# A change to a kernel

A Trainium2 kernel in raw Bass. Each change is traced through the code before it is run; then its result is given, and at the end why.

## The inputs

From the reference program:

~~~python
D_MODEL = 1024
BATCH = 1
SEQ = 2048
DEPTH = 1
CHUNK = 64
POOL_WIDTH = D_MODEL // 2
N_POOL_GROUPS = 4
POOL_GROUP = POOL_WIDTH // N_POOL_GROUPS
POOL_WINDOWS = (2, 4, 8, 16)
CONV_WIDTH = D_MODEL // 2
CONV_K = 3
N_BRANCHES = 2
N_EXPERTS = 64
TOP_K = 8
EXPERT_HIDDEN = 256
SHARED_HIDDEN = 256
ROUTED_SCALE = 2.5
ROW_BLOCK = 128
EPS = 1e-6
IN_COLS = POOL_WIDTH + 3 * CONV_WIDTH + N_BRANCHES * D_MODEL
kernel_name = "hybrid_pool_shortconv_moe_block"
_drawn_inputs = setup_inputs
def setup_inputs(seed: int = 0) -> dict:
    key = jax.random.key(seed)
    ks = jax.random.split(key, 24)
    f32 = jnp.float32
    nrm = lambda k, shape, fan_in: jax.random.normal(k, shape, f32) * (fan_in ** -0.5)
    d = D_MODEL
    return {
        "x": jax.random.normal(ks[0], (BATCH, SEQ, d), f32),
        "g_mix": 1.0 + 0.05 * jax.random.normal(ks[1], (d,), f32),
        "w_in": nrm(ks[2], (d, IN_COLS), d),
        "b_gate": 0.05 * jax.random.normal(ks[3], (N_BRANCHES * d,), f32),
        "w_pool_group": nrm(ks[4], (N_POOL_GROUPS, POOL_GROUP, POOL_GROUP), POOL_GROUP),
        "pool_scale": 1.0 + 0.1 * jax.random.normal(ks[5], (POOL_WIDTH,), f32),
        "w_pool_out": nrm(ks[6], (POOL_WIDTH, d), POOL_WIDTH),
        "conv_w": nrm(ks[7], (CONV_K, CONV_WIDTH), CONV_K),
        "w_conv_out": nrm(ks[8], (CONV_WIDTH, d), CONV_WIDTH),
        "w_o": nrm(ks[9], (d, d), d),
        "g_ffn": 1.0 + 0.05 * jax.random.normal(ks[10], (d,), f32),
        "w_router": nrm(ks[11], (d, N_EXPERTS), d),
        "router_bias": 0.01 * jax.random.normal(ks[12], (N_EXPERTS,), f32),
        "e_gate": nrm(ks[13], (N_EXPERTS, d, EXPERT_HIDDEN), d),
        "e_up": nrm(ks[14], (N_EXPERTS, d, EXPERT_HIDDEN), d),
        "e_down": nrm(ks[15], (N_EXPERTS, EXPERT_HIDDEN, d), EXPERT_HIDDEN),
        "s_gate": nrm(ks[16], (d, SHARED_HIDDEN), d),
        "s_up": nrm(ks[17], (d, SHARED_HIDDEN), d),
        "s_down": nrm(ks[18], (SHARED_HIDDEN, d), SHARED_HIDDEN),
        "g_final": 1.0 + 0.05 * jax.random.normal(ks[19], (d,), f32),
    }
def setup_inputs(seed=0):
    import zlib
    import numpy as np
    out = dict(_drawn_inputs(seed))
    spreads = {}
    factors = {}
    for name, (base, spread) in spreads.items():
        noise = np.random.default_rng([zlib.crc32(name.encode()), seed]).standard_normal(out[name].shape)
        drawn = base * np.exp(spread * noise) if base else spread * noise
        out[name] = __import__('jax').numpy.asarray(drawn.astype(out[name].dtype))
    for name, factor in factors.items():
        out[name] = (out[name] * factor).astype(out[name].dtype)
    return out
~~~

## The kernel

This version passes the check below. Parts that the changes do not touch are left out, as marked.

~~~python
from contextlib import ExitStack
from typing import NamedTuple
import numpy as np
import concourse.bass as bass
from concourse import mybir
F32 = mybir.dt.float32
F32R = mybir.dt.float32r
BF16 = mybir.dt.bfloat16
I32 = mybir.dt.int32
U32 = mybir.dt.uint32
ALU = mybir.AluOpType
ACT = mybir.ActivationFunctionType
AX = mybir.AxisListType
P = 128
D = 1024
S = 2048
KD = D // P
T = 512
NCH = S // T
TT = T // P
NT = S // P
G = 4
WINDOWS = (2, 4, 8, 16)
HALO = 16
MT = D // P
UNITS = 48
MERGE0, BACK0 = 4 * G, 4 * G + 3 * MT
NE = 64
TOPK = 8
H = 256
# ... lines 31 to 36 stand in the diff
NBT = (NB + P - 1) // P
LINE = 16
Q = 4
DQ = D // Q
TILES = 4
ROWS = S
LISTS = NE + 2
SHARED_LIST = NE + 1
PIECES = 6
class Slots(NamedTuple):
    quarters: object
    token: object
    weight: object
def wait(eng, sem, value):
    if isinstance(value, int) and value <= 0:
        return
    eng.wait_ge(sem, value)
def carry(eng, marks):
    eng.sem_inc(marks[eng.engine.name], 1)
def ds1(i):
    return bass.ds(i, 1)
def inverse_root(nc, pool, dst, src, minus_half):
    nc.gpsimd.tensor_scalar(dst, src, EPS, None, ALU.add)
    pool.drain()
    return nc.gpsimd.tensor_tensor(dst, dst, minus_half[:, :], ALU.pow)
def build(nc, x, units, wgroup, pool_scale, conv_w, b_gate, g_mix, g_ffn, g_final, w_router,
          router_bias, experts, inv_count, ident, tri, iotas, out):
    acc = nc.dram_tensor("acc", [S + P, D], F32, kind="Internal").ap()
    h2_dram = nc.dram_tensor("h2_dram", [S + P, D], F32, kind="Internal").ap()
    acc_odd = nc.dram_tensor("acc_odd", [S + P, D], F32, kind="Internal").ap()
    lists = nc.dram_tensor("lists", [LISTS * ROWS, 2], I32, kind="Internal").ap()
    with ExitStack() as ctx:
        def sem(name):
            return ctx.enter_context(nc.semaphore(name))
        marks = {n: sem(f"mark_{n}") for n in ("Pool", "PE", "DVE", "SP", "Activation")}
        table = ctx.enter_context(nc.sbuf_tensor("table", [1, 2 * NB + 2], I32))
        slots = Slots(ctx.enter_context(nc.sbuf_tensor("slot_quarters", [P, NBT * P, Q], I32)),
                      ctx.enter_context(nc.sbuf_tensor("slot_token", [P, NBT * P], F32)),
                      ctx.enter_context(nc.sbuf_tensor("slot_weight", [P, NBT * P], F32)))
        expert_raw = ctx.enter_context(nc.sbuf_tensor("expert_raw", [P, PIECES, D], F32))
        piece_in = [sem(f"piece_in{p}") for p in range(PIECES)]
        route(nc, sem, marks, table, slots, expert_raw, piece_in, experts, acc, acc_odd, h2_dram, lists, x, units,
              wgroup, pool_scale, conv_w, b_gate, g_mix, g_ffn, w_router, router_bias, inv_count, ident, tri, iotas)
        mixture(nc, sem, marks, table, slots, expert_raw, piece_in, (acc, acc_odd), h2_dram, experts, ident,
                g_final, out)
def route(nc, sem, marks, table, slots, expert_raw, piece_in, experts, acc, acc_odd, h2_dram, lists, x, units,
# ... lines 83 to 88 left out
    with ExitStack() as ctx:
        def sb(name, shape, dt=F32):
            return ctx.enter_context(nc.sbuf_tensor(name, shape, dt))
# ... lines 92 to 97 left out
        gffn = sb("gffn", [P, D])
# ... lines 99 to 107 left out
        raw = sb("raw", [P, 2, D])
# ... lines 109 to 121 left out
        x2 = sb("x2", [P, TT, D])
        h2 = sb("h2", [P, D])
        h2t = sb("h2t", [P, KD, P])
        junk = sb("junk", [P, D], BF16)
        YCOL, YTAIL = TT + 1, TT + 2
        mean = sb("mean", [P, YTAIL + TT])
        rstd = sb("rstd", [P, YTAIL + TT])
        minus_half = sb("minus_half", [P, 1])
# ... lines 130 to 154 left out
        tokid = sb("tokid", [P, NT], I32)
        pay = sb("pay", [P, TOPK, 2], I32)
        dest = sb("dest", [P, TOPK], I32)
        tail_pay = wg[:, 3, 0:2 * TT * TOPK].bitcast(I32).rearrange("p (i k two) -> p i k two", i=TT, two=2)
        tail_dest = wg[:, 3, 2 * TT * TOPK:3 * TT * TOPK].bitcast(I32).rearrange("p (i k) -> p i k", i=TT)
        blank = hot[:, 0:4, :].bitcast(I32).rearrange("p k (b two) -> p (k b) two", two=2)
        shared_list = hot[:, 4, 0:2 * (S // P)].bitcast(I32).rearrange("p (b two) -> p b two", two=2)
        nblk_i = bg[0:NE, 0:1].bitcast(I32)
# ... lines 163 to 168 left out
        end_i = bg[0:NE, 3:4].bitcast(I32)
        odd = bg[0:NE, 4:5]
        spread = h2t[:, KD - Q:KD, :]
        row_i = sb("row_i", [P, NBT], I32)
        block_list = raw[:, 0, 0:NBT * 2 * P].bitcast(I32).rearrange("p (t w) -> p t w", t=NBT)
        block_tok = raw[:, 1, 0:NBT * P].rearrange("p (t w) -> p t w", t=NBT)
        part_i = sb("part_i", [P, 1], I32)
# ... lines 176 to 246 left out
        def first_turned(i, half):
            bank = (proj[half] if i % 2 == 0 else banks[half][:, :])
# ... lines 249 to 257 left out
        def _(sp):
# ... lines 259 to 274 left out
            for dst, src in ((wg, wgroup), (icnt, inv_count), (pscale[:, 0:G], pool_scale), (cw, conv_w),
# ... lines 276 to 278 left out
                sp.dma_start(dst[tuple(slice(None) for _ in src.shape)], src).then_inc(const_in, 16)
            sp.dma_start(ones[:, :], iotas[0, :, 0:P]).then_inc(const_in, 16)
            load_units(0, 2, UNITS)
            with sp.Fori(0, NCH - 1) as b:
# ... lines 283 to 289 left out
                carry(sp, marks)
                sp.wait_ge(y_normed, c * TT)
                carry(sp, marks)
# ... lines 293 to 296 left out
            carry(sp, marks)
            sp.wait_ge(x_in[1], 16 * (NCH * TT // 2 - 1))
            carry(sp, marks)
# ... lines 300 to 306 left out
        def _(pool):
            def x_load(n, s):
                pool.wait_ge(x_turned, n - 1)
                carry(pool, marks)
                pool.dma_start(xin[s][:, :], x_tiles[ds1(n % NT)].rearrange("a p d -> p (a d)")
                               ).then_inc(x_in[s], 16)
            def x_norm(n, col):
                pool.wait_ge(x_mean, n + 1)
                carry(pool, marks)
                inverse_root(nc, pool, rstd[:, col:col + 1], mean[:, col:col + 1], minus_half
                             ).then_inc(x_rstd, 1)
            def y_norm(n, col=YCOL):
                pool.wait_ge(y_mean, n + 1)
                carry(pool, marks)
                inverse_root(nc, pool, rstd[:, col:col + 1], mean[:, col:col + 1],
                             minus_half).then_inc(y_rstd, 1)
            def scatter(n, dest=dest, pay=pay):
                pool.wait_ge(dest_ready, n + 2)
                carry(pool, marks)
# ... lines 326 to 329 left out
            nc.gpsimd.memset(minus_half[:, :], -0.5)
# ... lines 331 to 341 left out
            nc.gpsimd.iota(tokid[:, :], pattern=[[P, NT]], base=0, channel_multiplier=1
                           ).then_inc(rows_made, 1)
            pool.wait_ge(rows_made, 1)
            carry(pool, marks)
# ... lines 346 to 367 left out
            carry(pool, marks)
# ... lines 369 to 382 left out
            def tail_norm(q):
                col = slice(YTAIL + q, YTAIL + q + 1)
                pool.wait_ge(y_eps, q + 1)
                nc.gpsimd.tensor_tensor(rstd[:, col], mean[:, col], minus_half[:, :], ALU.pow).then_inc(y_rstd, 1)
# ... lines 387 to 392 left out
            pool.wait_ge(list_out, 16 * TOPK * NT + 16)
            for s in range(2):
                pool.wait_ge(x_in[s], 16 * (NCH * TT // 2 - 1))
            carry(pool, marks)
            pool.wait_ge(rows_ready, 1)
            carry(pool, marks)
# ... lines 399 to 404 left out
        def _(pe):
            def three(out_, sh, sl, vh, vl, first, last):
                nc.tensor.matmul(out_, sl, vh, start=first, stop=False)
                nc.tensor.matmul(out_, sh, vl, start=False, stop=False)
                return nc.tensor.matmul(out_, sh, vh, start=False, stop=last)
            def unit(u, k, out_):
                pe.wait_ge(unit_ready, u + 1)
                s = k % 2
                for kd in range(KD):
                    last = three(out_, uh[s][:, kd, :], ul[s][:, kd, :], hh[:, kd, :], hl[:, kd, :],
                                 kd == 0, kd == KD - 1)
                last.then_inc(unit_done, 1)
            def group(c, g):
# ... lines 418 to 421 left out
                three(ps_a[:, :], wgh[:, g, :], wgl[:, g, :], ph[:, :], pl[:, :], True, True
# ... lines 423 to 452 left out
            def front(c, before=None):
                u = c * UNITS
                pe.wait_ge(x_split, (c + 1) * TT)
                carry(pe, marks)
# ... lines 457 to 467 left out
                if before is not None:
                    pe.wait_ge(x2_added, c * 8 + 4)
                    carry(pe, marks)
                with pe.Fori(0, MT // 2) as i:
                    for d in range(2):
# ... lines 473 to 489 left out
                        for dst, vh, vl, k0 in ((ps_a, ah, al, 0), (ps_b, bh, bl, G)):
                            for g in range(G):
                                last = three(dst[:, :], uh[s][:, k0 + g, :], ul[s][:, k0 + g, :],
# ... lines 493 to 496 left out
            def back(c):
                u = c * UNITS + BACK0
                with pe.Fori(0, 2) as h:
                    for v in range(4):
# ... lines 501 to 505 left out
                        for i in range(TT):
# ... lines 507 to 510 left out
                            for kk in range(2):
                                kd = 2 * v + kk
                                tok = slice(i * P, (i + 1) * P)
                                last = three(banks[i][:, :], mh[:, kd, tok], ml[:, kd, tok],
                                             vh[:, kk, :], vl[:, kk, :], kd == 0, kd == KD - 1)
# ... lines 516 to 523 left out
            def tail(c):
                n = c * TT
                sums = [proj[0], proj[1], ps_a[:, :], ps_b[:, :]]
                def half(g, parts=range(4)):
                    i, h = TAIL_HALVES[g]
                    for v in parts:
# ... lines 530 to 538 left out
                        for kk in range(2):
                            kd = 2 * v + kk
                            tok = slice(i * P, (i + 1) * P)
                            last = three(sums[g % 4], mh[:, kd, tok], ml[:, kd, tok],
                                         vh[:, kk, :], vl[:, kk, :], kd == 0, kd == KD - 1)
                    if v == 3:
                        last.then_inc(half_done, 1)
                for v in range(4):
                    for g in range(3):
                        half(g, (v,))
                half(3)
                half(4)
                turn_y(n)
                half(5)
                router(n)
                turn_y(n + 1)
                half(6, (0, 1))
                count(n)
                half(6, (2, 3))
                router(n + 1)
                turn_y(n + 2)
                half(7)
# ... lines 561 to 607 left out
            for g in range(Q):
# ... lines 609 to 612 left out
        def _(act):
# ... lines 614 to 626 left out
            def square(src, col, signal):
                act.drain()
                nc.scalar.activation(junk[:, :], src, ACT.Square, scale=float(D) ** -0.5,
                                     accum_out=mean[:, col]).then_inc(signal, 1)
# ... lines 631 to 633 left out
            def y_square(i, added, col=YCOL):
# ... lines 635 to 637 left out
                carry(act, marks)
                square(src, slice(col, col + 1), y_mean)
# ... lines 640 to 652 left out
            def a_high(c, g):
                act.wait_ge(mixed_done, c * G + g + 1)
                copy(ah[:, g, :], ps_a[:, :], scale=pscale[:, g:g + 1]).then_inc(a_hi, 1)
# ... lines 656 to 693 left out
            def back(c):
                base = c * UNITS + BACK0
                with act.Fori(0, 2) as h:
                    for v in range(4):
# ... lines 698 to 700 left out
                        if v % 2 == 0:
# ... lines 702 to 704 left out
                            carry(act, marks)
                            square(xin[1 - s][:, :], bass.ds(h * 2 + s + 1, 1), x_mean)
            act.wait_ge(halo_zero, 1)
            nc.scalar.activation(junk[:, 0:HALO], uhalo[:, 0, :], ACT.Square)
# ... lines 709 to 712 left out
            for i in range(TT):
                act.wait_ge(first_in[i] if i < 2 else res_in, 16)
                carry(act, marks)
                square(x2[:, i, :], slice(i, i + 1), x_mean)
            for i in range(TT):
                act.wait_ge(x_turned, i + 1)
                for half in range(2):
                    last = copy(hh[:, 4 * half:4 * half + 4, i * P:(i + 1) * P], first_turned(i, half))
# ... lines 721 to 728 left out
            carry(act, marks)
            square(xin[0][:, :], slice(TT, TT + 1), x_mean)
# ... lines 731 to 759 left out
            act.wait_ge(h2_out, 16 * NT + 16)
        @block.vector
        def _(dve):
# ... lines 763 to 769 left out
            def x_scale(n, src, s, col):
                dve.wait_ge(x_rstd, n + 1)
                V.scalar_tensor_tensor(out=xin[s][:, :], in0=src, scalar=rstd[:, col],
                                       in1=gmix[:, :], op0=ALU.mult, op1=ALU.mult
# ... lines 774 to 778 left out
            def y_scale(i, n, col=YCOL):
# ... lines 780 to 783 left out
                V.scalar_tensor_tensor(out=h2[:, :], in0=src, scalar=rstd[:, col:col + 1],
                                       in1=gffn[:, :], op0=ALU.mult, op1=ALU.mult
                                       ).then_inc(y_normed, 1)
            def pool_group(c, g):
# ... lines 788 to 790 left out
                while width < w:
                    lo = 2 * width - 1 + (HALO - w)
                    V.tensor_tensor(win[turn][:, lo:], src[:, lo:], src[:, lo - width:HALO + T - width],
                                    ALU.add)
                    dve.drain()
                    src, width, turn = win[turn], 2 * width, 1 - turn
                V.scalar_tensor_tensor(out=pooled[:, :], in0=src[:, HALO:], scalar=1.0 / w,
                                       in1=ubuf[:, HALO:], op0=ALU.mult, op1=ALU.subtract)
                if isinstance(c, int) and c == 0:
                    dve.drain()
                    V.tensor_tensor(src[:, HALO:2 * HALO], src[:, HALO:2 * HALO], icnt[:, g, :], ALU.mult)
# ... lines 802 to 810 left out
            def a_low(c, g):
                dve.wait_ge(a_hi, c * G + g + 1)
                V.scalar_tensor_tensor(out=al[:, g, :], in0=ps_a[:, :], scalar=pscale[:, g:g + 1],
                                       in1=ah[:, g, :], op0=ALU.mult, op1=ALU.subtract
                                       ).then_inc(a_split, 1)
            def conv_cv(c, q):
# ... lines 817 to 819 left out
                V.tensor_tensor(cv[:, 2:], csb[:, :], proj[0], ALU.mult).then_inc(cv_done, 1)
                dve.drain()
                V.tensor_copy(cvhalo[:, q, :], cv[:, T:T + 2])
                V.tensor_scalar(tap, cv[:, 0:T], cw[:, q, 0:1], None, ALU.mult)
                for j in (1, 2):
                    dve.drain()
                    V.scalar_tensor_tensor(out=tap, in0=cv[:, j:j + T], scalar=cw[:, q, j:j + 1],
                                           in1=tap, op0=ALU.mult, op1=ALU.add)
                dve.drain()
            def conv_b(c, q):
                dve.wait_ge(unit_done, c * UNITS + 4 * q + 4)
                V.tensor_tensor(bcv, proj[1], tap, ALU.mult)
# ... lines 832 to 836 left out
            def choose(n, pay=pay, shared=True):
                dve.wait_ge(scored, n + 2)
                V.tensor_tensor(biased[:, :], sc[:, :], rbias[:, :], ALU.add)
# ... lines 840 to 850 left out
                V.tensor_tensor(hotx, hot[:, :, :], sc[:, None, :].to_broadcast([P, TOPK, NE]), ALU.mult)
                V.tensor_reduce(mask[:, :], hot[:, :, :].rearrange("p k e -> p e k"), AX.X, ALU.add
                                ).then_inc(masked, 1)
                dve.drain()
                V.tensor_reduce(w8[:, :], hotx, AX.X, ALU.add)
                dve.drain()
                V.tensor_reduce(den[:, :], w8[:, :], AX.X, ALU.add)
# ... lines 858 to 860 left out
                if shared:
                    dve.wait_ge(list_out, n * (16 * TOPK) + 16)
                V.tensor_copy(pay[:, :, 0], tokid[:, (slice(n, n + 1) if isinstance(n, int) else ds1(n))]
                              .to_broadcast([P, TOPK]))
                V.tensor_scalar(pay[:, :, :].bitcast(F32)[:, :, 1], w8[:, :], den[:, 0:1], SCALE,
                                ALU.mult, ALU.mult)
                dve.drain()
            def place(n, dest=dest):
                dve.wait_ge(ranked, n + 2)
                V.tensor_tensor(rank[:, :], banks[3][:, 0:NE], taken[:, :], ALU.add)
                dve.drain()
                V.tensor_tensor(taken[:, :], taken[:, :], banks[3][:, NE:2 * NE], ALU.add)
                V.tensor_tensor(total[:, :], total[:, :], banks[3][0:NE, 2 * NE:2 * NE + 1], ALU.add)
                V.tensor_tensor(hotx, hot[:, :, :], rank[:, None, :].to_broadcast([P, TOPK, NE]), ALU.mult)
                dve.drain()
                V.tensor_reduce(r8[:, :], hotx, AX.X, ALU.add)
                dve.drain()
                V.scalar_tensor_tensor(out=dest[:, :], in0=idxf[:, :], scalar=float(ROWS),
                                       in1=r8[:, :], op0=ALU.mult, op1=ALU.add).then_inc(dest_ready, 1)
                dve.drain()
            def front(c, before=None):
# ... lines 882 to 893 left out
                with dve.Fori(0, MT // 2) as i:
                    if before is not None:
                        y_scale(i, i + before * TT)
                    for d in range(2):
# ... lines 898 to 910 left out
                        V.tensor_tensor(m1, siga[:, :], ps_a[:, :], ALU.mult)
                        V.tensor_tensor(m2, sigb[:, :], ps_b[:, :], ALU.mult).then_inc(branches_read, 1)
                        dve.drain()
                        V.tensor_tensor(m1, m1, m2, ALU.add)
# ... lines 915 to 923 left out
            def back(c):
                base = c * UNITS + BACK0
                with dve.Fori(0, 2) as h:
                    for v in range(4):
# ... lines 928 to 930 left out
                        if v == 3:
                            dve.wait_ge(res_in, (c + 1) * 16)
                            for i in range(TT):
# ... lines 934 to 937 left out
                                part = x2[:, i, bass.ds(h * (D // 2), D // 2)]
                                V.tensor_tensor(part, part, banks[i][:, :], ALU.add
# ... lines 940 to 954 left out
            def first_low(i):
                dve.wait_ge(x_hi, i + 1)
                tok = slice(i * P, (i + 1) * P)
                for half in range(2):
                    ks = slice(4 * half, 4 * half + 4)
                    last = V.tensor_tensor(hl[:, ks, tok], first_turned(i, half), hh[:, ks, tok],
                                           ALU.subtract)
                last.then_inc(x_split, 1)
            for i in range(TT):
                if i >= 2:
                    dve.wait_ge(x_turned, i - 1)
                x_scale(i, x2[:, i, :], i % 2, slice(i, i + 1))
# ... lines 967 to 974 left out
            x_scale(TT, xin[0][:, :], 0, slice(TT, TT + 1))
# ... lines 976 to 990 left out
            def add_half(g):
                i, h = TAIL_HALVES[g]
                dve.wait_ge(half_done, g + 1)
                part = x2[:, i, h * (D // 2):(h + 1) * (D // 2)]
                V.tensor_tensor(part, part, sums[g % 4], ALU.add).then_inc(x2_added, 1)
            def tail_scale(q):
                col = slice(YTAIL + q, YTAIL + q + 1)
                dve.wait_ge(y_mean, n + q + 1)
                V.tensor_scalar(mean[:, col], mean[:, col], EPS, None, ALU.add).then_inc(y_eps, 1)
# ... lines 1000 to 1006 left out
            add_half(0)
            low(6)
            add_half(1)
            low(7)
            add_half(2)
            add_half(3)
            tail_scale(0)
            add_half(4)
            add_half(5)
# ... lines 1016 to 1018 left out
            add_half(6)
            tail_scale(2)
            tail_choose(1)
            add_half(7)
# ... lines 1023 to 1030 left out
            V.tensor_scalar(total[:, :], total[:, :], float(P - 1), None, ALU.add)
# ... lines 1032 to 1035 left out
            V.tensor_tensor(over[:, 0:NE], tri[0:NE, 0:NE], ident[0:NE, 0:NE], ALU.add)
# ... lines 1037 to 1045 left out
            V.tensor_tensor(odd[:, :], odd[:, :], ident[0:NE, NE - 1:NE], ALU.mult)
            dve.drain()
            V.tensor_tensor(bend[:, :], banks[0][0:NE, 0:1], odd[:, :], ALU.add)
            V.tensor_tensor(nblk[:, :], nblk[:, :], odd[:, :], ALU.add)
# ... lines 1050 to 1053 left out
            V.scalar_tensor_tensor(out=row_f, in0=eid_col, scalar=float(ROWS // P), in1=block_no,
                                   op0=ALU.mult, op1=ALU.add)
            V.tensor_scalar(past, eid_col, NE - 0.5, float(ROWS // P), ALU.is_ge, ALU.mult)
# ... lines 1057 to 1059 left out
            V.tensor_tensor(row_f, row_f, past, ALU.add)
            dve.drain()
            V.tensor_scalar(row_i[:, :], row_f, float(LISTS * ROWS // P - 1), None, ALU.min
# ... lines 1063 to 1066 left out
            V.tensor_scalar(eid_f[:, :], eid_ps, 1.0, None, ALU.add)
# ... lines 1068 to 1071 left out
            V.tensor_tensor(first_f[:, :], first_f[:, :], over[0:1, :], ALU.mult)
# ... lines 1073 to 1075 left out
            V.tensor_tensor(table[:, NB:2 * NB], first_f[:, :], eid_f[:, :], ALU.mult)
            V.tensor_copy(quarter[:, :], part_i[:, :])
            for g in range(Q):
                V.tensor_copy(spread[:, g, :].rearrange("p (q t) -> p q t", q=Q),
                              ident[:, None, g * (P // Q):(g + 1) * (P // Q)].to_broadcast([P, Q, P // Q]))
# ... lines 1081 to 1086 left out
            dve.wait_ge(tok_turned, 1)
            V.tensor_copy(slots.token[:, 0:NB], proj[0][:, 0:NB]).then_inc(tok_ready, 1)
            V.tensor_copy(slots.weight[:, 0:NB], proj[1][:, 0:NB])
            dve.wait_ge(tok_spread, 1)
            for g in range(Q):
                V.tensor_scalar(slots.quarters[:, 0:NB, g], banks[g][:, 0:NB], float(Q), quarter[:, 0:1],
                                ALU.mult, ALU.add)
            dve.drain()
def mixture(nc, sem, marks, table, slots, raw, piece_in, accs, h2_dram, experts, ident_in, g_final, out):
    acc_tiles = [a.rearrange("(n p) d -> n p d", p=P) for a in accs]
    out_tiles = out.rearrange("(n p) d -> n p d", p=P)
    h2_quarters = h2_dram.rearrange("r (q d) -> (r q) d", q=Q)
    KP = KD // 2
    PQ = P // Q
    with ExitStack() as ctx:
        def sb(name, shape, dt=F32):
            return ctx.enter_context(nc.sbuf_tensor(name, shape, dt))
# ... lines 1104 to 1109 stand in the diff
        xl = [sb(f"xl{s}", [P, KD, P], F32R) for s in range(2)]
        sg = sb("sg", [P, H])
        hid = sb("hid", [P, H])
        hth = [sb(f"hth{s}", [P, 2, P], F32R) for s in range(2)]
        htl = [sb(f"htl{s}", [P, 2, P], F32R) for s in range(2)]
        y = [sb(f"y{s}", [P, D]) for s in range(2)]
        tile_acc = [y[0], y[1], raw[:, 0, :], raw[:, 1, :]]
# ... lines 1117 to 1125 stand in the diff
        ps_h = ctx.enter_context(nc.psum_tensor("ps_h", [P, 2, P], F32))
        ps_y = [ctx.enter_context(nc.psum_tensor(f"ps_y{s}", [P, D], F32)) for s in range(2)]
        ident_ready = sem("ident_ready")
        gfin_in = sem("gfin_in")
        piece_hi = sem("piece_hi")
        piece_ready = sem("piece_ready")
        idx_ready = sem("idx_ready")
        xs_in = [sem(f"xs_in{s}") for s in range(2)]
        xs_turned = sem("xs_turned")
        xs_hi = sem("xs_hi")
        xs_split = sem("xs_split")
        gu_done = sem("gu_done")
        gate_sig = sem("gate_sig")
        hid_ready = sem("hid_ready")
        hid_turned = sem("hid_turned")
        hid_hi = sem("hid_hi")
        hid_split = sem("hid_split")
        down_done = sem("down_done")
        y_ready = sem("y_ready")
        y_out = [sem(f"y_out{s}") for s in range(2)]
# ... lines 1146 to 1152 stand in the diff
        block = ctx.enter_context(nc.Block())
        def pairs(eng):
            return eng.value_load(table[0:1, 2 * NB + 1:2 * NB + 2], min_val=NE,
                                  max_val=NBMAX // 2)
        def expert_of(eng, j):
            at = slice(j, j + 1) if isinstance(j, int) else ds1(j)
            return eng.value_load(table[0:1, at], min_val=0, max_val=NE)
        def opened(eng, j):
            return eng.value_load(table[0:1, bass.ds(j + NB, 1)], min_val=0, max_val=NE)
        @block.sync
        def _(sp):
            def load_expert(e):
                for p in range(PIECES):
                    wait(sp, piece_ready, (e - 1) * PIECES + p + 1)
                    src = experts[e] if isinstance(e, int) else experts[ds1(e % (NE + 1))].rearrange(
                        "a p f d -> p (a f) d")
                    sp.dma_start(raw[:, p, :], src[:, p, :]).then_inc(piece_in[p], 16)
            sp.dma_start(ident[:, :], ident_in).then_inc(ident_ready, 16)
            load_expert(1)
            sp.dma_start(gfin[:, :], g_final).then_inc(gfin_in, 16)
# ... lines 1173 to 1175 left out
                for d in (1, 2):
                    e = opened(sp, i * 2 + d)
                    with sp.If(e > 0):
                        load_expert(e + 1)
            for p in range(PIECES):
                sp.wait_ge(piece_in[p], 16 * (NE + 2))
            for s in range(2):
                sp.wait_ge(y_out[s], n * 16 + 16)
            carry(sp, marks)
            def load_tile(t):
                k = t % TILES
                if t >= TILES:
                    sp.wait_ge(tile_out[k], t // TILES * 16)
                sp.dma_start(tile_acc[k][:, :], acc_tiles[0][t]).then_inc(tile_in[k], 16)
                sp.dma_start(tile_odd[k], acc_tiles[1][t]).then_inc(tile_in[k], 16)
            for t in range(TILES):
# ... lines 1192 to 1197 stand in the diff
                for g in range(Q):
                    nc.gpsimd.indirect_dma_start(
                        xs[s][:, g * DQ:(g + 1) * DQ], None, h2_quarters,
                        bass.IndirectOffsetOnAxis(ap=gidx[s][:, g:g + 1], axis=0), **bound
                        ).then_inc(xs_in[s], 16)
            def gather_routed(s):
                gather(s, bounds_check=S * Q - 1, oob_is_err=False)
            def scatter(s):
                nc.gpsimd.indirect_dma_start(
                    accs[s], bass.IndirectOffsetOnAxis(ap=sidx[s][:, 0:1], axis=0), y[s][:, :], None,
                    bounds_check=S - 1, oob_is_err=False, compute_op=ALU.add).then_inc(y_out[s], 16)
            nc.gpsimd.memset(minus_half[:, :], -0.5)
            for j in range(6):
                if j == 2:
                    for s in range(2):
                        pool.dma_start(y[s][:, 0:P], h2_dram[S:S + P, 0:P]).then_inc(y_out[s], 16)
                pool.wait_ge(idx_ready, j + 1)
                if j >= 2:
                    pool.wait_ge(xs_turned, j - 1)
                    gather_routed(j % 2)
                else:
                    gather(j % 2)
            n = pairs(pool)
            with pool.Fori(0, n) as i:
                for d in (1, 2):
                    s = d % 2
                    pool.wait_ge(y_ready, i * 2 + (d + 2))
                    pool.wait_ge(y_out[1 - s], i * 16 + 16)
                    carry(pool, marks)
                    scatter(1 - s)
                    pool.wait_ge(idx_ready, i * 2 + (d + 6))
# ... lines 1229 to 1247 stand in the diff
                nc.tensor.matmul(out_, sl, vh, start=first, stop=False)
                nc.tensor.matmul(out_, sh, vl, start=False, stop=False)
                return nc.tensor.matmul(out_, sh, vh, start=False, stop=last)
            def piece(slot, p):
                if isinstance(slot, int):
                    return wh[:, slot * PIECES + p, :], wl[:, slot * PIECES + p, :]
                return tuple(w[:, ds1(slot * PIECES + p), :].rearrange("q a f -> q (a f)")
                             for w in (wh, wl))
            def gate_up(j, s, e):
                pe.wait_ge(xs_split, j + 1)
                wait(pe, hid_ready, j - 1)
                slot = e % 2
                for p in range(KP):
                    if p in (0, KP - 1) or isinstance(j, int) and j == 0:
                        ready = p + 1 if isinstance(j, int) and j == 0 or p else KP - 1
                        pe.wait_ge(piece_ready, e * PIECES + ready)
                    ph_, pl_ = piece(slot, p)
                    for b in range(2):
                        kd = 2 * p + b
                        last = three(ps_gu[s][:, :], xh[s][:, kd, :], xl[s][:, kd, :],
                                     ph_[:, b * 512:(b + 1) * 512], pl_[:, b * 512:(b + 1) * 512],
                                     kd == 0, kd == KD - 1)
                last.then_inc(gu_done, 1)
            def down(j, s, e, shared=None):
                pe.wait_ge(hid_split, j + 1)
                if shared is None or shared < 2:
                    pe.wait_ge(y_ready, j + 1)
                else:
# ... lines 1276 to 1281 stand in the diff
                        last = three(ps_y[s][:, b * 512:(b + 1) * 512], hth[s][:, kk, :],
                                     htl[s][:, kk, :], ph_[:, b * 512:(b + 1) * 512],
                                     pl_[:, b * 512:(b + 1) * 512], kk == 0, kk == 1)
                last.then_inc(down_done, 1)
            def turn_hidden(j):
                pe.wait_ge(hid_ready, j + 1)
                wait(pe, hid_split, j)
                for kk in range(2):
                    last = nc.tensor.transpose(ps_h[:, kk, :], hid[:, kk * P:(kk + 1) * P], ident[:, :])
                last.then_inc(hid_turned, 1)
            pe.wait_ge(ident_ready, 16)
            pe.sem_inc(down_done, 1)
            n = pairs(pe)
            gate_up(0, 0, 0)
            turn_hidden(0)
            gate_up(1, 1, expert_of(pe, 1))
            with pe.Fori(0, n) as i:
# ... lines 1299 to 1306 left out
            for t in range(NT):
                down(n * 2 + t, t % 2, NE, t)
                if t + 1 < NT:
                    turn_hidden(n * 2 + (t + 1))
                if t + 2 < NT:
                    gate_up(n * 2 + (t + 2), t % 2, NE)
        @block.scalar
        def _(act):
            def copy(dst, src, **kw):
                return nc.scalar.activation(dst, src, ACT.Copy, **kw)
            def pieces_hi(e, lo, hi, j):
                if lo < KP:
                    wait(act, gu_done, j)
                if hi > KP:
                    act.wait_ge(down_done, j + 1)
# ... lines 1322 to 1335 left out
            def hidden_high(j, s):
                act.wait_ge(hid_turned, j + 1)
                act.wait_ge(down_done, j)
                copy(hth[s][:, :, :], ps_h[:, :, :]).then_inc(hid_hi, 1)
            def output(j, s, added):
                act.wait_ge(down_done, j + 2)
                act.wait_ge(y_out[s], added)
                copy(sidx[s][:, :], slots.token[:, ds1(j)])
                copy(y[s][:, :], ps_y[s][:, :], scale=slots.weight[:, ds1(j)]).then_inc(y_ready, 1)
# ... lines 1345 to 1353 left out
            with act.Fori(0, n) as i:
                for d in (1, 2):
# ... lines 1356 to 1360 left out
                    with act.If(before > 0):
                        pieces_hi(before, 3, KP, j)
                    hidden_high(j, s)
                    output(j - 1, 1 - s, i * 16 + 16)
                    with act.If(before > 0):
                        pieces_hi(before, KP, PIECES, j - 1)
                    e = opened(act, j)
                    with act.If(e > 0):
                        pieces_hi(e, 0, 3, j)
            def square(t):
                s, k = t % 2, t % TILES
                act.wait_ge(z_added, t + 1)
                wait(act, z_rstd, t - 1)
                carry(act, marks)
                act.drain()
                nc.scalar.activation(junk[:, :], tile_acc[k][:, :], ACT.Square, scale=float(D) ** -0.5,
                                     accum_out=mean[:, s:s + 1]).then_inc(z_mean, 1)
            def load_rows(t):
                s = t % 2
                act.wait_ge(xs_turned, n * 2 + (t - 1))
                carry(act, marks)
                for q in range(Q):
# ... lines 1383 to 1399 stand in the diff
            def pieces_lo(e, lo, hi):
                for p in range(lo, hi):
                    dve.wait_ge(piece_hi, e * PIECES + (p + 1))
                    at = (e % 2) * PIECES + p
                    h_, l_ = (w[:, at, :] if isinstance(at, int) else w[:, ds1(at), :].rearrange(
                        "q a f -> q (a f)") for w in (wh, wl))
                    V.tensor_tensor(l_, raw[:, p, :], h_, ALU.subtract).then_inc(piece_ready, 1)
            def x_turn(j, s, filled, signal=xs_in):
                dve.wait_ge(signal[s], filled)
                V.transpose(xt[s][:, :].rearrange("p (k g t) -> p g k t", k=KD, g=Q),
                            xs[s][:, :].rearrange("p (g k t) -> p g k t", g=Q, k=KD)).then_inc(xs_turned, 1)
            def x_index(j, s):
                at = slots.quarters[:, j, :] if isinstance(j, int) else slots.quarters[
                    :, ds1(j), :].rearrange("p a q -> p (a q)")
                V.tensor_copy(gidx[s][:, :], at).then_inc(idx_ready, 1)
            def x_low(j, s):
                dve.wait_ge(xs_hi, j + 1)
# ... lines 1417 to 1419 left out
            def hidden(j, s):
                dve.wait_ge(gate_sig, j + 1)
                wait(dve, hid_turned, j)
                V.tensor_tensor(hid[:, :], ps_gu[s][:, 0:H], sg[:, :], ALU.mult)
                dve.drain()
                V.tensor_tensor(hid[:, :], hid[:, :], ps_gu[s][:, H:2 * H], ALU.mult
                                ).then_inc(hid_ready, 1)
            def hidden_low(j, s):
                dve.wait_ge(hid_hi, j + 1)
                V.tensor_tensor(htl[s][:, :, :], ps_h[:, :, :], hth[s][:, :, :], ALU.subtract
# ... lines 1430 to 1447 left out
            dve.wait_ge(gfin_in, 16)
            n = pairs(dve)
            with dve.Fori(0, n) as i:
                for d in (1, 2):
                    j = i * 2 + d
                    s = d % 2
                    hidden(j, s)
                    x_low(j + 2, s)
                    before = opened(dve, j - 1)
                    with dve.If(before > 0):
                        pieces_lo(before, 3, KP)
                    hidden_low(j, s)
                    x_turn(j + 3, 1 - s, i * 64 + (192 if d == 1 else 192))
                    x_index(j + 5, 1 - s)
                    with dve.If(before > 0):
                        pieces_lo(before, KP, PIECES)
# ... lines 1464 to 1485 stand in the diff
                if t + 3 < NT:
                    if t + 3 < AHEAD:
# ... lines 1488 to 1502 stand in the diff
    rows = lambda v: np.ascontiguousarray(np.broadcast_to(v.reshape(1, -1), (P, v.size)))
    slices = lambda w: w.reshape(-1, P, w.shape[1]).transpose(1, 0, 2)
    def column(w, m):
        return slices(w)[:, :, m * P:(m + 1) * P]
    w_in = a["w_in"]
    o = [0, G, 2 * G, 3 * G, 4 * G, 4 * G + MT]
    units = []
    for q in range(G):
        units += [column(w_in, o[n] + q) for n in (0, 2, 3, 1)]
    for m in range(MT):
        units += [column(w_in, o[4] + m), column(w_in, o[5] + m),
                  np.concatenate([column(a["w_pool_out"], m), column(a["w_conv_out"], m)], axis=1)]
    wo = slices(a["w_o"])
    for h in range(2):
        for v in range(4):
            units.append(wo[:, 2 * v:2 * v + 2, h * 512:(h + 1) * 512])
    units = np.stack([u.reshape(P, D) for u in units])
    def quarters(w):
        return w.reshape(Q, KD, P // Q, w.shape[1]).transpose(0, 2, 1, 3).reshape(P, KD, w.shape[1])
    def expert(gate, up, down):
        gu = np.concatenate([quarters(gate), quarters(up)], axis=2).reshape(P, KD // 2, D)
        return np.concatenate([gu, slices(down)], axis=1)
    experts = np.empty((NE + 1, P, PIECES, D), np.float32)
# ... lines 1526 to 1533 left out
    return {
        "x": a["x"].reshape(S, D),
# ... lines 1536 to 1551 left out
def kernel(**inputs):
# ... lines 1553 to 1558 left out
    out = nc.dram_tensor("out", (S, D), F32, kind="ExternalOutput").ap()
    build(nc, out=out, **args)
    r = run_bass_kernel_spmd(nc, [arrays], core_ids=[0])
    return r.results[0]["out"].reshape(1, S, D)
~~~

## The check

Each version is built for the chip and then run in the instruction-level simulator with its race detector on. The run must end, and the outputs must be finite and agree with the reference within bounds. A version can fail by a data race, a semaphore race, a deadlock, NaN or inf, wrong values, a read of memory that it has not written, or a refusal by the build. The simulator fills memory that was never written with NaN and refuses most reads of bytes that still belong to an earlier tile.

## Change 1, to the kernel above

~~~diff
--- before.py
+++ after.py
@@ -31,6 +31,7 @@
 SCALE = 2.5
 EPS = 1e-6
 SHARED_BLOCKS = S // P
+EARLY = 8
 AHEAD = 6
 NBMAX = S * TOPK // P + 2 * NE - 8
 NB = NBMAX + AHEAD
@@ -1104,6 +1105,8 @@
         ident = sb("eye2", [P, P])
         wh = sb("expert_hi", [P, 2 * PIECES, D], F32R)
         wl = sb("expert_lo", [P, 2 * PIECES, D], F32R)
+        gidx = [sb(f"gidx{s}", [P, Q], I32) for s in range(2)]
+        sidx = [sb(f"sidx{s}", [P, 1], I32) for s in range(2)]
         xs = [sb(f"xs{s}", [P, D]) for s in range(2)]
         xt = [sb(f"xt{s}", [P, D]) for s in range(2)]
         xh = [sb(f"xh{s}", [P, KD, P], F32R) for s in range(2)]
@@ -1117,9 +1120,7 @@
         tile_odd = [raw[:, 2 + k, :] for k in range(TILES)]
         gfin = sb("gfin", [P, D])
         junk = sb("junk2", [P, D], BF16)
-        gidx = [sb(f"gidx{s}", [P, Q], I32) for s in range(2)]
-        sidx = [sb(f"sidx{s}", [P, 1], I32) for s in range(2)]
-        mean = sb("mean2", [P, 2])
+        mean = sb("mean2", [P, 3])
         rstd = sb("rstd2", [P, 2])
         minus_half = sb("minus_half2", [P, 1])
         ps_gu = [ctx.enter_context(nc.psum_tensor(f"ps_gu{s}", [P, 512], F32)) for s in range(2)]
@@ -1146,7 +1147,9 @@
         rows_in = [sem(f"rows_in{s}") for s in range(2)]
         tile_in = [sem(f"tile_in{k}") for k in range(TILES)]
         tile_out = [sem(f"tile_out{k}") for k in range(TILES)]
+        last_out = sem("last_out")
         z_added = sem("z_added")
+        z_eps = sem("z_eps")
         z_mean = sem("z_mean")
         z_rstd = sem("z_rstd")
         z_normed = sem("z_normed")
@@ -1192,6 +1195,14 @@
                 load_tile(t)
             for t in range(TILES, NT):
                 load_tile(t)
+            sp.wait_ge(z_normed, NT - 1)
+            sp.dma_start(out_tiles[NT - 2], tile_acc[(NT - 2) % TILES][:, :]).then_inc(last_out, 16)
+            for h in range(2):
+                half = slice(h * (D // 2), (h + 1) * (D // 2))
+                sp.wait_ge(z_normed, NT + h)
+                sp.dma_start(out_tiles[NT - 1][:, half], tile_acc[(NT - 1) % TILES][:, half]
+                             ).then_inc(last_out, 16)
+            sp.wait_ge(last_out, 48)
         @block.gpsimd
         def _(pool):
             def gather(s, **bound):
@@ -1229,19 +1240,23 @@
                     pool.wait_ge(xs_turned, i * 2 + (d + 4))
                     carry(pool, marks)
                     gather_routed(1 - s)
-            def finish(t):
-                s, k = t % 2, t % TILES
-                pool.wait_ge(z_mean, t + 1)
-                carry(pool, marks)
-                inverse_root(nc, pool, rstd[:, s:s + 1], mean[:, s:s + 1], minus_half
-                             ).then_inc(z_rstd, 1)
+            def tile_root(t):
+                s = t % 2
+                pool.wait_ge(z_eps, t + 1)
+                nc.gpsimd.tensor_tensor(rstd[:, s:s + 1], mean[:, s:s + 1], minus_half[:, :], ALU.pow
+                                        ).then_inc(z_rstd, 1)
+            def store(t):
+                k = t % TILES
                 pool.wait_ge(z_normed, t + 1)
                 carry(pool, marks)
                 pool.dma_start(out_tiles[t], tile_acc[k][:, :]).then_inc(tile_out[k], 16)
-            for t in range(NT):
-                finish(t)
+            for t in range(NT - 2):
+                tile_root(t)
+                store(t)
+            tile_root(NT - 2)
+            tile_root(NT - 1)
             for k in range(TILES):
-                pool.wait_ge(tile_out[k], NT // TILES * 16)
+                pool.wait_ge(tile_out[k], (NT - 2 - k + TILES - 1) // TILES * 16)
         @block.tensor
         def _(pe):
             def three(out_, sh, sl, vh, vl, first, last):
@@ -1276,6 +1291,15 @@
                     pe.wait_ge(z_added, shared - 1)
                 pe.wait_ge(piece_ready, e * PIECES + PIECES)
                 slot = e % 2
+                if shared == NT - 1:
+                    for b in range(2):
+                        for kk in range(2):
+                            ph_, pl_ = piece(slot, KP + kk)
+                            last = three(ps_y[s][:, b * 512:(b + 1) * 512], hth[s][:, kk, :],
+                                         htl[s][:, kk, :], ph_[:, b * 512:(b + 1) * 512],
+                                         pl_[:, b * 512:(b + 1) * 512], kk == 0, kk == 1)
+                        last.then_inc(down_done, 1)
+                    return
                 for kk in range(2):
                     ph_, pl_ = piece(slot, KP + kk)
                     for b in range(2):
@@ -1383,17 +1407,31 @@
                     act.dma_start(xs[s][q * PQ:(q + 1) * PQ, :].rearrange("p (g d) -> p g d", g=Q),
                                   h2_dram[t * P:(t + 1) * P, q * DQ:(q + 1) * DQ].rearrange(
                                       "(g p) d -> p g d", g=Q)).then_inc(rows_in[s], 16)
+            def square_half(h):
+                t = NT - 1
+                k = t % TILES
+                act.wait_ge(z_added, NT + h)
+                if h == 0:
+                    act.wait_ge(z_rstd, t - 1)
+                carry(act, marks)
+                act.drain()
+                half = slice(h * (D // 2), (h + 1) * (D // 2))
+                nc.scalar.activation(junk[:, half], tile_acc[k][:, half], ACT.Square, scale=float(D) ** -0.5,
+                                     accum_out=mean[:, 1 + h:2 + h]).then_inc(z_mean, 1)
             for t in range(1, NT):
+                if t >= EARLY:
+                    square(t - 2)
                 gate_sigmoid(n * 2 + t, t % 2)
                 if t + 2 < NT:
                     x_high(n * 2 + (t + 2), t % 2)
                 hidden_high(n * 2 + t, t % 2)
-                if t >= 2:
+                if 2 <= t < EARLY:
                     square(t - 2)
                 if t + AHEAD - 1 < NT:
                     load_rows(t + AHEAD - 1)
             square(NT - 2)
-            square(NT - 1)
+            for h in range(2):
+                square_half(h)
         @block.vector
         def _(dve):
             V = nc.vector
@@ -1464,22 +1502,42 @@
                     e = opened(dve, j)
                     with dve.If(e > 0):
                         pieces_lo(e, 0, 3)
-            def add_tile(t):
-                s, k = t % 2, t % TILES
+            def sum_tile(t):
+                k = t % TILES
                 dve.wait_ge(tile_in[k], (t // TILES + 1) * 32)
                 V.tensor_tensor(tile_acc[k][:, :], tile_acc[k][:, :], tile_odd[k], ALU.add)
+            def add_shared(t):
+                s, k = t % 2, t % TILES
                 dve.drain()
                 dve.wait_ge(down_done, n * 2 + (t + 2))
                 V.tensor_tensor(tile_acc[k][:, :], tile_acc[k][:, :], ps_y[s][:, :], ALU.add
                                 ).then_inc(z_added, 1)
-            def scale_tile(t):
+            def add_half(h):
+                t = NT - 1
+                half = slice(h * (D // 2), (h + 1) * (D // 2))
+                acc_half = tile_acc[t % TILES][:, half]
+                dve.wait_ge(down_done, n * 2 + (t + 2 + h))
+                V.tensor_tensor(acc_half, acc_half, ps_y[t % 2][:, half], ALU.add).then_inc(z_added, 1)
+            def add_eps(t):
+                s = t % 2
+                dve.wait_ge(z_mean, t + 1)
+                V.tensor_scalar(mean[:, s:s + 1], mean[:, s:s + 1], EPS, None, ALU.add).then_inc(z_eps, 1)
+            def scale(t, cols):
                 s, k = t % 2, t % TILES
                 dve.wait_ge(z_rstd, t + 1)
-                V.scalar_tensor_tensor(out=tile_acc[k][:, :], in0=tile_acc[k][:, :], scalar=rstd[:, s:s + 1],
-                                       in1=gfin[:, :], op0=ALU.mult, op1=ALU.mult
+                V.scalar_tensor_tensor(out=tile_acc[k][:, cols], in0=tile_acc[k][:, cols],
+                                       scalar=rstd[:, s:s + 1], in1=gfin[:, cols], op0=ALU.mult, op1=ALU.mult
                                        ).then_inc(z_normed, 1)
             for t in range(1, NT):
+                if t >= EARLY:
+                    add_shared(t - 2)
                 hidden(n * 2 + t, t % 2)
+                if 3 <= t < EARLY:
+                    add_eps(t - 3)
+                if t == EARLY:
+                    add_eps(t - 3)
+                if t >= EARLY:
+                    add_eps(t - 2)
                 if t + 2 < NT:
                     x_low(n * 2 + (t + 2), t % 2)
                 hidden_low(n * 2 + t, t % 2)
@@ -1488,15 +1546,27 @@
                         x_turn(n * 2 + (t + 3), (t + 3) % 2, n * 64 + ((t + 3) // 2 + 1) * 64)
                     else:
                         x_turn(n * 2 + (t + 3), (t + 3) % 2, (t + 3 - AHEAD) // 2 * 64 + 64, rows_in)
-                if t >= 2:
-                    add_tile(t - 2)
-                if t >= 3:
-                    scale_tile(t - 3)
-            add_tile(NT - 2)
-            scale_tile(NT - 3)
-            add_tile(NT - 1)
-            scale_tile(NT - 2)
-            scale_tile(NT - 1)
+                if 2 <= t < EARLY:
+                    sum_tile(t - 2)
+                    add_shared(t - 2)
+                if 3 <= t <= EARLY:
+                    scale(t - 3, slice(0, D))
+                if EARLY <= t < NT - 1:
+                    scale(t - 2, slice(0, D))
+                if t >= EARLY - 1:
+                    sum_tile(t - 1)
+            sum_tile(NT - 1)
+            add_shared(NT - 2)
+            scale(NT - 3, slice(0, D))
+            add_eps(NT - 2)
+            add_half(0)
+            add_half(1)
+            dve.wait_ge(z_mean, NT + 1)
+            V.tensor_scalar(mean[:, 1:2], mean[:, 1:2], mean[:, 2:3], EPS, ALU.add, ALU.add
+                            ).then_inc(z_eps, 1)
+            scale(NT - 2, slice(0, D))
+            for h in range(2):
+                scale(NT - 1, slice(h * (D // 2), (h + 1) * (D // 2)))
 def lay_out(x, g_mix, w_in, b_gate, w_pool_group, pool_scale, w_pool_out, conv_w, w_conv_out, w_o,
             g_ffn, w_router, router_bias, e_gate, e_up, e_down, s_gate, s_up, s_down, g_final):
     a = {k: np.asarray(v) for k, v in locals().items()}
~~~

### Trace

1. The hunks, in order.
- `EARLY = 8`: new constant.
- `gidx`, `sidx` move ahead of `xs`: the SBUF addresses from `xs` to `junk` shift. `mean` grows from [P, 2] to [P, 3].
- New semaphores `last_out`, `z_eps`.
- SP stores tile 14 and the two halves of tile 15 on `last_out`.
- Pool: `finish` splits into `tile_root` (waits `z_eps`, pow only) and `store` (tiles 0 to 13 only). The final `tile_out` counts change.
- PE: `down` for `shared == 15` runs bank by bank, with two `down_done` increments.
- ACT: `square(t - 2)` moves to the top of the trip for t >= 8; `square_half` writes `mean[:, 1]`, `mean[:, 2]`.
- DVE: `add_tile` splits into `sum_tile`, `add_shared`, `add_half`; `add_eps` is new; the loop is reordered.

2. DVE order, by trip (hidden, x_low, hidden_low in place).
- t=2: sum(0), shared(0).
- t=3: eps(0), sum(1), shared(1), scale(0).
- t=7: eps(4), sum(5), shared(5), scale(4), sum(6).
- t=8: shared(6), hidden, eps(5), eps(6), scale(5), scale(6), sum(7).
- t=9: shared(7), hidden, eps(7), scale(7), sum(8).
- t=14: shared(12), eps(12), scale(12), sum(13).
- t=15: shared(13), eps(13), no scale, sum(14).
- Tail: sum(15), shared(14), scale(13), eps(14), half(0), half(1), final eps, scale(14), scale(15) twice.

Every tile gets each step once. Totals: `z_added` 15 + 2 = 17, `z_eps` 15 + 1 = 16, `z_mean` 15 + 2 = 17, `z_rstd` 16, `z_normed` 15 + 2 = 17. Each has one incrementing engine.

3. Can the earlier `sum_tile` deadlock? `sum_tile(7)` at t=8 waits `tile_in[3] >= 64`. SP loads tile 7 after `tile_out[3] >= 16`, the store of tile 3, which follows scale(3) at t=6. `sum_tile(15)` needs the store of tile 11, scaled at t=13. `sum_tile(14)` needs tile 10, scaled at t=12. Each need lies earlier in the DVE stream.

4. Can t=8 deadlock? ACT opens with `square(6)`: `z_added >= 7`, `z_rstd >= 5`. `add_shared(6)` waits `down_done >= 2n + 8`. PE `down(2n+6)` needs `hid_split >= 2n+7` and `z_added >= 5`, both from earlier DVE trips. `z_rstd >= 5` is root(4), after eps(4) at t=7 and after Pool has issued store(3). DVE `eps(5)` needs `z_mean >= 6` (ACT t=7), `eps(6)` needs 7 (just made). Pool runs root(5), waits `z_normed >= 6` from scale(5), then root(6), and scale(6) follows. The chain has no cycle.

5. Can the tail deadlock? Pool `store(13)` waits `z_normed >= 14`, given by `scale(NT - 3)` ahead of `add_eps(NT - 2)`. root(14) waits `z_eps >= 15`, root(15) 16. `square_half(0)` waits `z_added >= 16` and `z_rstd >= 14`, root(13), done at t=15. `add_half(h)` waits `down_done >= 2n + 17 + h`; with the initial `pe.sem_inc`, `down(j)` brings the count to j + 2, so the two banks give 2n+17 and 2n+18. The counts are met.

6. `mean` hazards. `square(t)` overwrites column s after `wait(act, z_rstd, t - 1)`, root(t-2) complete. That root waited on `z_eps`, so the DVE write and the Pool read both precede it. `add_eps` waits `z_mean >= t + 1`. `square_half(0)` writes column 1 after root(13). Column 2 is first written by `square_half(1)`, and the DVE reads it after `z_mean >= NT + 1 = 17`. Each half is scaled by `D ** -0.5`, so the two sums add to the mean square; `(m1 + m2) + EPS` is right. `junk` writes sit behind `act.drain()`.

7. `rstd` hazard: the old `finish` held root(t) behind `z_normed`. Does root(t) overwrite `rstd[:, s]` while scale(t-2) reads it? For t <= 14, Pool has waited in `store(t - 1)` for `z_normed >= t`, which covers scale(t-2). root(15) writes column 1, last read by scale(13), covered by `store(13)`'s `z_normed >= 14`. `scale(14)` reads column 0 only. Closed by `pool.wait_ge(z_normed, t + 1)`.

8. Same-engine order on the DVE. The Trainium skill, page "VectorE: DVE Perf Modes", warns that a read after a write on the DVE is unsafe without a semaphore wait. `add_shared` starts with `dve.drain()`, so sum(t) completes before shared(t). `add_half` has no drain. Does it read `tile_acc[3]` before `sum_tile(15)` lands? Between them stands `add_shared(NT - 2)`, whose `dve.drain()` follows sum(15). `scale(t)` reaches shared(t) through `z_added`, `z_mean`, `z_eps`, `z_rstd`. The final eps writes column 1, last written on the DVE by eps(13), ordered through root(13) and `square_half(0)`. The two half-scales touch disjoint columns.

9. PSUM in the last tile. `ps_y[1]` is [P, 1024] fp32: 4 KiB, two banks. The Trainium skill, page "PSUM — Partial Sum Buffer", forbids two engines on one bank and quadrant at once. `add_half(0)` reads columns 0:512 while PE writes 512:1024. Allocation: `ps_gu` one bank each, `ps_h` 1024 bytes, then `ps_y`. If `ps_y` started 1 KiB into a bank, the existing 512-column matmuls would straddle two banks, which the one-bank rule excludes; the halves are whole banks. Each bank's group opens with `kk == 0` as start. `down(15)` waits `z_added >= 14`, shared(13), the previous reader of `ps_y[1]`.

10. Stores. SP: `z_normed >= 15` is scale(14), tile 14 in slot 2; 16 and 17 are the halves of tile 15. The three DMAs share `last_out`, and the single wait is for the full 48, which no partial set of increments can meet. Pool counts `(14 - k + 3) // 4 * 16`: 64, 64, 48, 48. Slot 0 stores 0, 4, 8, 12; slot 1 stores 1, 5, 9, 13; slot 2 stores 2, 6, 10; slot 3 stores 3, 7, 11. These agree. SP's largest reload wait is `tile_out[k] >= 48`, reached on all slots. `tile_odd[k]` reloads follow the store, hence the sum.

11. The moved `gidx`, `sidx`. They now lie over other bytes of `route`'s freed SBUF. `gidx` is written by the DVE in `x_index` before Pool's `idx_ready` wait; `sidx` is written by ACT in `output` before `y_ready`. Whether late `route` DMAs still touch those bytes depends on the block ending in `route`, whose lines are left out. `mean` grows by 4 bytes a partition.

12. Operand legality. The final `tensor_scalar` takes one fp32 pointer scalar on the same partitions and one fp32 immediate, `out` aliasing `in` exactly. `tile_root` has the form of `tail_norm`: Pool, SBUF operands only. `minus_half` is written by the Pool memset at the start; the removed `pool.drain()` of `inverse_root` used to stand between it and the pow. Each core reads its own 16 partitions, and long semaphore chains through Pool's later DMAs lie between. An explicit wait on the memset is not among the printed lines; this remains a small risk.

13. Weighing. Counts match, no cycle appears, and each new access has a wait or drain. The riskiest are `add_half` reading `tile_acc[3]`, closed by `dve.drain()` in `add_shared(NT - 2)`, and the `minus_half` read, ordered only indirectly. The forecast is a pass, with a data race as the residual risk.

Verdict before the run: it passes the check (chance of passing: 77 in 100).

### Result

The version failed with a data race.

~~~text
RaceCondition: Single-core race (core 0)
READ(minus_half2) without proper synchronization with prior op WRITE(minus_half2) which is Pool instruction #248, but this READ is only synchronized with Pool instructions through #247.
Prior Instruction I-6196 :  PL Memset out=[dt.float32@minus_half2_set:[[1, 128], [1, 1]]] mode=Const constant=3204448256 
Current Instruction I-6358 :  PL TensorTensor wait:S[z_eps]>=1 out=[dt.float32@rstd2_set:[[2, 128], [1, 1]]] in=[dt.float32@mean2_set:[[3, 128], [1, 1]], dt.float32@minus_half2_set:[[1, 128], [1, 1]]] op=AluOpType.pow  update:S[z_rstd]++1
  F
~~~

## Trying a fix

Step 12 named it: Pool memset #248 of `minus_half2`, Pool known complete only through #247 at root(0), `z_eps` >= 1. `tile_root` dropped the `pool.drain()` of `inverse_root`. A repair must supply Pool completion; one drain beside the memset covers all sixteen roots. No other printed Pool read shows this slip.

~~~diff
--- before.py
+++ after.py
@@ -1219,4 +1219,5 @@
                     bounds_check=S - 1, oob_is_err=False, compute_op=ALU.add).then_inc(y_out[s], 16)
             nc.gpsimd.memset(minus_half[:, :], -0.5)
+            pool.drain()
             for j in range(6):
                 if j == 2:
~~~

The drain completes the memset before Pool issues anything later, so every pow in `tile_root` finds it ordered. It waits on no semaphore, so it adds no deadlock, count or space. The run stopped at root(0), so the reordered sums, the `mean` columns and the three `last_out` stores are still unproven. Their waits recount correctly, which makes a pass likely, with a hidden second race as the remaining risk. Chance of passing: 88 in 100.

The patched version passed the check.

The run confirms that a drain after the memset removes the race and that no other check fails; the patched version was not run on a chip. The drain cures the fault and keeps all of the change. It also makes Pool's first gathers wait for the memset to finish, an order that they do not need. A drain just before `for t in range(NT - 2)` would order the same read.

## Why change 1 failed

The deciding rule comes from the message: a Pool read of what Pool wrote needs a synchronization that covers the write, and program order is not one. Before the change, the drain in `inverse_root`, called by `finish`, supplied it.

The Trainium skill, page "GPSIMD Engine Reference", warns of stale reads where a different Q7 core wrote the partitions. Here each core reads its own, and the whole expert loop lies between, so harm on a chip is unlikely.

The trace in hindsight. Step 12 found the spot and let it go. It relied on "long semaphore chains through Pool's later DMAs lie between", which treats issue order as completion order. No chain starts at the memset, since it increments nothing.

"An explicit wait on the memset is not among the printed lines" was handled as an uncertainty. Kernel and diff together print the whole Pool block of `mixture`, and after the change it holds no drain and no wait on a Pool compute increment before `tile_root(0)`. Step 13's "ordered only indirectly" was false: the read was unordered. Its "each new access has a wait or drain" was false for the same read, since the wait on `z_eps` does not cover the memset. The forecast should have been a failure with a data race.

The counts in steps 2 to 7 and 10 hold on recount. `add_half`, step 13's other risk, is unchanged in the patched version, which passed.

To carry over. When a change replaces a helper that contains a drain, list every earlier access on that engine that the drain ordered, one-time memsets of constants included, and find what now orders each before the next access that conflicts with it. A semaphore increment on the earlier access helps only if something waits on it. DMAs and waits issued in between on the same queue do not count unless their chain starts at a completion that covers the earlier access.
